# A change to a kernel

A Trainium2 kernel in Tile. Each change is traced through the code before it is run; then its result is given, and at the end why.

## The inputs

From the reference program:

~~~python
D_MODEL = 2048
BATCH = 1
SEQ = 256
DEPTH = 1
NSA_HEADS = 8
NSA_GROUPS = 2
NSA_HPG = NSA_HEADS // NSA_GROUPS
NSA_HD = 128
CMP_LEN = 32
CMP_STRIDE = 16
CMP_HID = 256
SLC_LEN = 64
SLC_TOPK = 16
WINDOW = 512
Q_BLOCK = 128
ML_HEADS = 4
ML_DQK = 128
ML_DV = 256
ML_CHUNK = 64
ML_CONV = 4
D_FF = 5632
FFN_CONV = 3
ALPHA = (2 * DEPTH) ** 0.25
BETA = (8 * DEPTH) ** -0.25
LN_EPS = 1e-5
NEG_INF = -1e30
IN_SIZES = (NSA_HEADS * NSA_HD, 3 * 2 * NSA_GROUPS * NSA_HD, 3 * NSA_HEADS,
            2 * ML_HEADS * ML_DQK, ML_HEADS * ML_DV, 2 * ML_HEADS, ML_HEADS * ML_DV, 2 * D_MODEL)
IN_COLS = (NSA_HEADS * NSA_HD + 3 * 2 * NSA_GROUPS * NSA_HD + 3 * NSA_HEADS
           + 2 * ML_HEADS * ML_DQK + ML_HEADS * ML_DV + 2 * ML_HEADS + ML_HEADS * ML_DV + 2 * D_MODEL)
kernel_name = "nsa_mlstm_convffn_hybrid"
_drawn_inputs = setup_inputs
def setup_inputs(seed: int = 0) -> dict:
    key = jax.random.key(seed)
    ks = jax.random.split(key, 24)
    def nrm(k, shape, scale):
        return jax.random.normal(k, shape, jnp.float32) * scale
    d = D_MODEL
    ml_qk_w = 2 * ML_HEADS * ML_DQK
    f_bias = jnp.linspace(3.0, 6.0, ML_HEADS)[None, :] + nrm(ks[9], (DEPTH, ML_HEADS), 0.1)
    i_bias = nrm(ks[10], (DEPTH, ML_HEADS), 0.1)
    return {
        "x": nrm(ks[0], (BATCH, SEQ, d), 1.0),
        "c": nrm(ks[1], (BATCH, d), 1.0),
        "w_ada": nrm(ks[2], (DEPTH, d, 6 * d), d ** -0.5),
        "b_ada": nrm(ks[3], (DEPTH, 6 * d), 0.01),
        "w_in": nrm(ks[4], (DEPTH, d, IN_COLS), d ** -0.5),
        "cmp_pe": nrm(ks[5], (DEPTH, 2, CMP_LEN, NSA_HD), 0.02),
        "cmp_w1": nrm(ks[6], (DEPTH, 2, CMP_LEN * NSA_HD, CMP_HID), (CMP_LEN * NSA_HD) ** -0.5),
        "cmp_w2": nrm(ks[7], (DEPTH, 2, CMP_HID, NSA_HD), CMP_HID ** -0.5),
        "ml_conv_w": nrm(ks[8], (DEPTH, ML_CONV, ml_qk_w), ML_CONV ** -0.5),
        "ml_conv_b": nrm(ks[11], (DEPTH, ml_qk_w), 0.01),
        "ml_gate_b": jnp.concatenate([i_bias, f_bias], axis=-1),
        "ml_norm_g": 1.0 + nrm(ks[12], (DEPTH, ML_HEADS * ML_DV), 0.02),
        "w_br_nsa": nrm(ks[13], (DEPTH, NSA_HEADS * NSA_HD, d), (NSA_HEADS * NSA_HD) ** -0.5),
        "w_br_ml": nrm(ks[14], (DEPTH, ML_HEADS * ML_DV, d), (ML_HEADS * ML_DV) ** -0.5),
        "w_o": nrm(ks[15], (DEPTH, d, d), BETA * d ** -0.5),
        "w_up": nrm(ks[16], (DEPTH, d, 2 * D_FF), d ** -0.5),
        "ffn_conv_w": nrm(ks[17], (DEPTH, FFN_CONV, D_FF), FFN_CONV ** -0.5),
        "ffn_conv_b": nrm(ks[18], (DEPTH, D_FF), 0.01),
        "w_down": nrm(ks[19], (DEPTH, D_FF, d), BETA * D_FF ** -0.5),
        "ln_g": 1.0 + nrm(ks[20], (DEPTH, 2, d), 0.02),
        "ln_b": nrm(ks[21], (DEPTH, 2, d), 0.01),
    }
def setup_inputs(seed=0):
    import zlib
    import numpy as np
    out = dict(_drawn_inputs(seed))
    spreads = {}
    factors = {'b_ada': 6.782,
     'cmp_pe': 198.59,
     'ml_conv_b': 23.334,
     'ml_norm_g': 92.963,
     'ffn_conv_b': 22.893,
     'ln_b': 3.865}
    for name, (base, spread) in spreads.items():
        noise = np.random.default_rng([zlib.crc32(name.encode()), seed]).standard_normal(out[name].shape)
        drawn = base * np.exp(spread * noise) if base else spread * noise
        out[name] = __import__('jax').numpy.asarray(drawn.astype(out[name].dtype))
    for name, factor in factors.items():
        out[name] = (out[name] * factor).astype(out[name].dtype)
    return out
~~~

## The kernel

This version passes the check below. Parts that the changes do not touch are left out, as marked.

~~~python
from contextlib import ExitStack
import concourse.bass as bass
import concourse.tile as tile
from concourse import mybir
from concourse._compat import with_exitstack
F32 = mybir.dt.float32
F32R = mybir.dt.float32r
AF = mybir.ActivationFunctionType
ALU = mybir.AluOpType
AX = mybir.AxisListType
PSUM = bass.MemoryType.PSUM
P = 128
S = 256
D = 2048
KD = D // P
H, G, HPG, HD = 8, 2, 4, 128
NCMP = 15
CMP_LEN, CMP_STRIDE = 32, 16
MH, MDV = 4, 256
DFF = 5632
KF = DFF // P
ALPHA = 2 ** 0.25
EPS = 1e-5
NEG = -1e30
SCALE = HD ** -0.5
# ... lines 26 to 40 stand in the diff
PTV = 2
YA = 2
ACOLS = 2596
AW = 392
A_MO, A_G, A_IF, A_V, A_MV = 0, 1024, 1048, 1056, 1568
C_ID, C_U, C_CADD, C_C01, C_SEL, C_ONE, C_N = 0, 128, 256, 288, 320, 352, 360
(R_C, R_BADA, R_CW, R_CB, R_PE, R_NG, R_N) = (0, 16, 112, 144, 152, 216, 224)
R_FB, R_FN = 3 * KF, 4 * KF
@with_exitstack
def build(ctx: ExitStack, tc: tile.TileContext, d, out, dbg=None):
# ... lines 51 to 55 left out
    p0 = ctx.enter_context(tc.tile_pool(name="p0", bufs=1))
    wp = ctx.enter_context(tc.tile_pool(name="wp", bufs=1))
    psm = ctx.enter_context(tc.tile_pool(name="psm", bufs=4, space=PSUM))
    psa = ctx.enter_context(tc.tile_pool(name="psa", bufs=4, space=PSUM))
# ... lines 60 to 65 left out
    st0 = p0.tile([P, 4, 6], F32, name="st_0", tag="st", bufs=2)
    msk = p0.tile([P, P], F32, name="msk", tag="t2", bufs=NT2)
    xt = p0.tile([P, 2, D], F32, name="xt", tag="t16")
    ident = cst[:, C_ID:C_ID + P]
    upper = cst[:, C_U:C_U + P]
    ones = cst[:, C_ONE:C_ONE + 1].to_broadcast([P, P])
    sel4 = cst[:, C_SEL:C_SEL + 32]
# ... lines 73 to 78 stand in the diff
        return pool.tile([P, 512], dt, name=name, tag="b")
    def load(src):
        n = src.shape[-1]
# ... lines 82 to 88 stand in the diff
    def halves(off=0, offl=None):
        wh = wp.tile([P, 1024 + OFFN], F32R, name="wh", tag="wh", bufs=WB[1])[:, off:off + 1024]
        wl = wp.tile([P, 1024 + OFFN], F32R, name="wl", tag="wl", bufs=WB[2])
        offl = off if offl is None else offl
        return wh, wl[:, offl:offl + 1024]
    def load_split(src, off=0, offl=None):
# ... lines 95 to 102 stand in the diff
        nc.vector.tensor_sub(lo, t, hi)
    def mm_b(ps, wh, wl, i, xt, k, start, stop):
        a, b = wh[:, i * P:(i + 1) * P], wl[:, i * P:(i + 1) * P]
        mm(ps, a, xt[:, k, 0, :], start, False)
        mm(ps, a, xt[:, k, 1, :], False, False)
        mm(ps, b, xt[:, k, 0, :], False, stop)
    def mm_a(ps, xt, k, t, wh, wl, start, stop):
# ... lines 110 to 116 stand in the diff
        nc.scalar.activation(s, var, AF.Sqrt, bias=epsc)
        nc.vector.tensor_scalar(v, var, EPS, -0.5, op0=ALU.add, op1=ALU.mult)
        yield
        nc.vector.reciprocal(s, s)
        yield
        if n == 1:
            nc.vector.scalar_tensor_tensor(q, s, v, s, op0=ALU.mult, op1=ALU.mult)
# ... lines 124 to 126 left out
        yield
        nc.vector.scalar_tensor_tensor(out_ap, q, 1.5, s, op0=ALU.add, op1=ALU.mult)
        yield
    def rstd(var, out_ap, n, nm):
        for _ in rstd_steps(var, out_ap, n, nm):
            pass
    cs = t2([P, KD], "cs")
# ... lines 134 to 136 left out
    def load_x(t, c):
        nc.sync.dma_start(xt[:, t, c:c + 1024], d["x"][t * P:(t + 1) * P, c:c + 1024])
    def condition():
# ... lines 140 to 142 left out
        for i in range(4):
            ps = bank(psm, "ps_c")
            for j in range(4):
                nc.tensor.transpose(ps[:, j * P:(j + 1) * P],
                                    cs[:, 4 * i + j:4 * i + j + 1].to_broadcast([P, P]), ident)
            nc.scalar.copy(crow[:, i * 512:(i + 1) * 512], ps)
    def row_sum(t, m, k, i):
        return nc.vector.scalar_tensor_tensor(
            t, t, 1.0, crow[:, i * 1024:(i + 1) * 1024], op0=ALU.mult, op1=ALU.mult,
            accum_out=parts[:, row(m), k, i:i + 1])
    def summed(m, n, k0, k1):
        o, v = modc[:, m:m + n, k0:k1], parts[:, row(m):row(m) + n, k0:k1, :]
        nc.vector.tensor_add(o, v[:, :, :, 0], v[:, :, :, 1])
        nc.vector.tensor_add(o, o, bada[:, m:m + n, k0:k1])
    def ada_chunk(m, k):
        for i in range(2):
            t = load(d["w_ada"][(m * KD + k) * 2 + i])
            def products(t=t, i=i):
                ins = row_sum(t, m, k, i)
                if lows:
                    behind(ins, lows[-1])
            yield products
    def ada_cols(m, n, k0, k1, then=None):
        for k in range(k0, k1):
            for i in range(n):
                for j, products in enumerate(ada_chunk(m + i, k)):
                    if (k, i, j) != (k1 - 1, n - 1, 1):
                        yield products
        def last():
            products()
            summed(m, n, k0, k1)
            if then:
                then()
        yield last
    def ada_rows(m, dst, c):
        yield from ada_cols(m, 1, 8 * c, 8 * c + 8)
        for _ in range(YA):
            yield
        for i in range(2):
            k = 8 * c + 4 * i
            ps = bank(psa, "ps_adar")
            for j in range(4):
                nc.tensor.transpose(ps[:, j * P:(j + 1) * P],
                                    modc[:, m, k + j:k + j + 1].to_broadcast([P, P]), ident)
# ... lines 187 to 192 left out
    class Ticker:
# ... lines 194 to 201 left out
        def tick(self, n):
            self.flush()
            self.credit = self.credit + n if self.q else 0.0
            while self.credit >= 1 and self.q:
                self.credit -= 1
                try:
                    f = next(self.q[0])
                    if f:
                        self.late.append(f)
                except StopIteration:
                    self.q.pop(0)
                    self.credit += 1
        def until(self, ready):
            self.flush()
            while not ready():
                f = next(self.q[0])
                if f:
                    f()
        def drain(self):
            self.flush()
            while self.q:
                run_all(self.q.pop(0))
# ... lines 224 to 226 left out
    pg = gst.enter_context(tc.tile_pool(name="pg", bufs=1))
    def big(name, offset=0):
        t = p0.tile([P, 2 * KD * S + OFFN], F32R, name=name, tag="hT")[:, offset:offset + 2 * KD * S]
        return t.rearrange("p (k a b) -> p k a b", k=KD, a=2)
    hT = big("hT")
    nT = pg.tile([P, KD, S], F32, name="nT", tag="u16")
# ... lines 233 to 237 left out
    def nmr(mv):
        nc.vector.tensor_scalar(mv[:, 1:2], mv[:, 0:1], mv[:, 2:3], -1.0, op0=ALU.mult, op1=ALU.mult)
    def ln_start(st, nm):
        mv = p0.tile([P, 3], F32, name="mv_" + nm, tag="mv", bufs=4)
        nc.vector.bn_aggr(mv[:, 0:2], st)
        steps = rstd_steps(mv[:, 1:2], mv[:, 2:3], 1, nm)
        next(steps)
        return mv, steps
    def ln_aggr(st, nm):
        mv, steps = ln_start(st, nm)
        for _ in steps:
# ... lines 249 to 251 left out
    def normalise(c):
        for t in range(2):
            v = xt[:, t, c * 512:(c + 1) * 512]
            nc.scalar.activation(v, v, AF.Identity, bias=mvx[t][:, 1:2], scale=mvx[t][:, 2:3])
    def turn(p):
        ps = bank(psa, "ps_nT")
        for i in range(2):
            for t in range(2):
# ... lines 260 to 278 stand in the diff
        moded[0] = k1
    def ada_mod(k0, k1):
        while k0 < k1:
            k = k0 + 1 if k1 - k0 < 3 else k0 + 2
            yield from ada_cols(0, 2, k0, k, lambda k0=k0, k=k: modulate_in(k0, k))
            k0 = k
    gates0 = pg.tile([P, OFFN + 2 * NU0 * 512], F32, name="gates0", tag="gates0")[:, OFFN:]
    gates0 = gates0.rearrange("p (u t n) -> p u t n", u=NU0, t=2)
    ast = ExitStack()
    pa = ast.enter_context(tc.tile_pool(name="pa", bufs=1))
    identr = pa.tile([P, P], F32R, name="identr")
    maskr = pa.tile([P, P], F32R, name="maskr")
    accC = pa.tile([P, 4, S], F32, name="accC", tag="c4")
    KT = pa.tile([P, G, 2, 2, P], F32, name="KT")
    accQ = pa.tile([P, H, S], F32, name="accQ")
    MV1 = MDV + 1
    accM = pa.tile([P, 8, S], F32, name="accM", tag="m8")
# ... lines 296 to 298 left out
    def conv():
        for b in range(8):
            cw = lambda j: prm[:, R_CW + 4 * b + j:R_CW + 4 * b + j + 1]
            y = t2([P, S], "cvt")
            nc.scalar.activation(y, accM[:, b, :], AF.Identity, bias=prm[:, R_CB + b:R_CB + b + 1],
                                 scale=cw(3))
            for j in (2, 1, 0):
                sh = 3 - j
                nc.vector.scalar_tensor_tensor(y[:, sh:], accM[:, b, :S - sh], cw(j), y[:, sh:],
                                               op0=ALU.mult, op1=ALU.add)
            nc.scalar.activation(accM[:, b, :], y, AF.Silu)
    kcT = pa.tile([P, 2, 16], F32, name="kcT")
    vcm = pa.tile([16, 2, P], F32, name="vcm")
    def compress():
        gTs = []
        w2t = t2([P, 2, 2, P], "w2t")
        nc.sync.dma_start(w2t, d["cmp_w2"].rearrange("p (a b c) -> p a b c", a=2, b=2))
        for kv in range(2):
# ... lines 317 to 325 left out
            ps = bank(psa, "ps_hid")
            for i in range(8):
                t = load(d["cmp_w1"][kv * 8 + i])
                for l in range(4):
                    mm(ps[32 * l:32 * l + 32, :256],
                       xe[:, 4 * i + l, :, :].rearrange("p g n -> p (g n)"),
                       t[:, l * 256:(l + 1) * 256], i == 0, i == 7)
                yield
            hp = t2([P, 256], "hp")
            nc.vector.tensor_copy(hp, ps[:, :256])
            ps = bank(psa, "ps_hs")
            for ho in range(2):
                mm(ps[:, ho * 32:(ho + 1) * 32], hp[:, ho * P:(ho + 1) * P], sel4, True, True)
            gt = pa.tile([P, 2, 32], F32, name="gT%d" % kv)
            nc.scalar.activation(gt, ps[:, :64].rearrange("p (a b) -> p a b", a=2), AF.Gelu_apprx_tanh)
            gTs.append(gt)
        ps = bank(psa, "ps_kc")
        for ho in range(2):
            mm(ps[:, :32], w2t[:, 0, ho, :], gTs[0][:, ho, :], ho == 0, ho == 1)
        nc.vector.tensor_copy(kcT, ps[:, :32].rearrange("p (a b) -> p a b", a=2))
        ps = bank(psa, "ps_vc")
        for g in range(2):
            for ho in range(2):
                mm(ps[:16, g * P:(g + 1) * P], gTs[1][:, ho, g * 16:(g + 1) * 16], w2t[:, 1, ho, :],
                   ho == 0, ho == 1)
        nc.vector.tensor_copy(vcm, ps[:16, :2 * P].rearrange("p (a b) -> p a b", a=2))
    def dest_b(i):
# ... lines 353 to 356 left out
        if i < 8:
            return accQ[:, 2 * i - 8:2 * i - 6, :], None
        return accM[:, 2 * i - 16:2 * i - 14, :], None
    def keep_a(gi, c, pss):
        aw = AW if c < 4 else 512
        for t in range(2):
            dst, src = projA[:, t, c * AW:(c + 1) * AW], pss[t][:, :aw]
            if c >= 4:
                dst = mv1[:, t, 2 * c - 8:2 * c - 6, :MDV]
                src = src.rearrange("p (h v) -> p h v", v=MDV)
            if gi == 0:
                nc.scalar.copy(dst, src)
            else:
                nc.vector.tensor_add(dst, src, dst)
    def begin():
        kn = GROUPS[0]
        items = [it for k in range(kn) for it in [(k, m, i) for m in range(2) for i in range(2)] + [(k,)]]
        tiles = []
        def fetch(n):
            for _ in range(n):
                if len(tiles) < len(items):
                    it = items[len(tiles)]
                    tiles.append(load(d["w_in_v"][it[0]] if len(it) == 1 else
                                      d["w_ada"][(it[1] * KD + it[0]) * 2 + it[2]]))
        used = [0]
        def use():
            it, t = items[used[0]], tiles[used[0]]
            used[0] += 1
            if len(it) == 3:
                row_sum(t, it[1], it[0], it[2])
                fetch(1)
                return None
            wh, wl = halves()
            nc.scalar.copy(wh, t)
            def low():
                nc.vector.tensor_sub(wl, t, wh)
                fetch(1)
            return wh, wl, low
        def stats(t, c):
# ... lines 396 to 414 stand in the diff
        stats(1, 1)
        for _ in steps:
            pass
        nmr(mv)
        stats(1, 2)
        stats(1, 3)
        mv, steps = ln_start(st[1], "x1")
        mvx.append(mv)
        use()
# ... lines 424 to 472 stand in the diff
    gb = pa.tile([P, 8], F32, name="gb")
    nc.sync.dma_start(gb, d["ml_gate_b"][0:1, :].to_broadcast([P, 8]))
    gif = pa.tile([P, 2, 8], F32, name="gif")
    sm = pa.tile([P, 8, 2, 4], F32, name="sm")
    lf, mn, fc, uc, mc, em, den, rr = [sm[:, i] for i in range(8)]
    sc8 = pa.tile([P, 3, 16], F32, name="sc8")
    cadd = cst[:, C_CADD:C_CADD + 32].rearrange("p (t n) -> p t n", t=2)
    c01 = cst[:, C_C01:C_C01 + 32].rearrange("p (t n) -> p t n", t=2)
    def gate_steps(misc):
        mT, nT4 = misc[0:4, 0, :], misc[0:4, 2:4, :].rearrange("p a b -> p (a b)")
        Pc = misc[:, 1, :].rearrange("p (t h n) -> p t h n", t=2, h=H)
        Pf = Pc.rearrange("p t h n -> p (t h) n")
# ... lines 485 to 487 left out
        nc.vector.scalar_tensor_tensor(lf, gif[:, :, 4:8], -1.0, gif[:, :, 4:8], op0=ALU.mult, op1=ALU.min)
        nc.scalar.activation(lf, lf, AF.Exp)
        nc.scalar.activation(lf, lf, AF.Ln, bias=1.0)
        nc.vector.tensor_sub(lf, mn, lf)
        nc.scalar.activation(gsig, projA[:, :, A_G:A_G + 24], AF.Sigmoid)
        nc.scalar.activation(so, so, AF.Sigmoid)
        yield
        ps = bank(psa, "ps_F")
        mm(ps[:, 0:4], upper, lf[:, 0, :], True, True)
        mm(ps[:, 4:8], ones, lf[:, 0, :], True, False)
        mm(ps[:, 4:8], upper, lf[:, 1, :], False, True)
# ... lines 499 to 510 stand in the diff
        nc.scalar.activation(Pf, Pf, AF.Exp, scale=SCALE)
        nc.vector.tensor_reduce(sc8[:, 1, :], Pf, axis=AX.X, op=ALU.add)
        nc.vector.reciprocal(sc8[:, 1, :], sc8[:, 1, :])
        nc.vector.tensor_mul(sc8[:, 2, :].rearrange("p (t h) -> p t h", t=2),
# ... lines 515 to 535 stand in the diff
        while True:
            wh, wl = load_split(src[next(tiles)][:, :width * per], off)
            work()
            for i in range(per):
                yield wh[:, i * width:(i + 1) * width], wl[:, i * width:(i + 1) * width]
    wb, wa, wv = (stream(d[n], w, p, o, f) for n, w, p, o, f in (
        ("w_in_b", P, 8, OFFB, 0), ("w_in_a", AW, 2, 0, 0), ("w_in_v", 512, 2, 0, GROUPS[0])))
# ... lines 543 to 549 stand in the diff
                return
            comp.clear()
            tk.tick(rate[0])
        if nxt:
            if gi:
                v = [bank(psm, "ps_a%d" % i) for i in range(4)]
                for k in range(k0, k0 + kn):
                    tk.until(lambda: moded[0] > k)
                    for c in range(2):
                        wh, wl = next(wv)
                        for t in range(2):
                            mm_a(v[2 * c + t], hT, k, t, wh, wl, k == k0, k == k0 + kn - 1)
                for c in range(2):
                    keep_a(gi, 4 + c, v[2 * c:2 * c + 2])
            tk.add(ada_mod(k0 + kn, k0 + kn + GROUPS[gi + 1]))
            rate[0] = SUMS[gi][0]
        for b in range(NBLK):
            if b % 2 == 0:
                ps = bank(psa if nxt and b % 4 == 0 else psm, "ps_b")
# ... lines 569 to 574 stand in the diff
                       else ps.rearrange("p (a b) -> p a b", a=2))
                if gi == 0:
                    nc.scalar.copy(dst, src)
                else:
                    nc.vector.tensor_add(dst, src, dst)
                if not nxt and b == 3:
                    comp.append(compress())
                    tk.add(ada_cols(3, 2, 0, KD))
                if not nxt and b == NBLK - 1:
                    conv()
        if nxt:
            rate[0] = SUMS[gi][1]
        for c in range(4 if nxt else 6):
            pss = [bank(psm, "ps_a%d" % t) for t in range(2)]
            aw = AW if c < 4 else 512
            for k in range(k0, k0 + kn):
# ... lines 591 to 597 stand in the diff
                if c == 2:
                    while comp:
                        work()
                    misc = pa.tile([P, 4, S], F32, name="misc", tag="c4")
                    steps = gate_steps(misc)
                    next(steps)
        k0 += kn
        if gi == len(GROUPS) - 2:
            tk.drain()
    dump("hT", hT.bitcast(F32))
    dump("accC", accC)
    dump("accQ", accQ)
    dump("projA", projA)
    def rows_gen(w, i0, tiles, xT, nm):
        pss = [bank(psm, "ps_%s%d" % (nm, t)) for t in range(2)]
        for i in range(tiles):
            wh, wl = load_split(w[i0 + i])
            for j in range(2):
                k = 2 * i + j
                for t in range(2):
                    mm_a(pss[t], xT, k, t, wh[:, j * 512:(j + 1) * 512], wl[:, j * 512:(j + 1) * 512],
                         k == 0, k == 2 * tiles - 1)
            yield
        yield pss
    def rows(w, i0, tiles, xT, rate, nm):
        for pss in rows_gen(w, i0, tiles, xT, nm):
            if pss is None:
                tk.tick(rate)
        return pss
    held = {}
    def fill_gen():
        for u in range(NU0 + NU1):
            for pss in rows_gen(d["w_mg"], u * 8, 8, hT, "mg"):
                if pss is None:
                    yield
            if u < NU0:
                for t in range(2):
                    nc.scalar.copy(gates0[:, u, t, :], pss[t])
            else:
                held[u] = pss
    filler = fill_gen()
    def fill(n):
        for _ in range(n):
            if next(filler, 1) is None:
                tk.tick(RATES[0])
    y_nsaT = pg.tile([P, H, 2, S], F32R, name="y_nsaT", tag="u16")
# ... lines 644 to 653 stand in the diff
        nm = pa.tile([P, 4, 2], F32, name="nm", tag="nm", bufs=2)
        mr = maskr[:, None, :]
        for b in range(2 if t == 0 else 4):
            ps = bank(psa, "ps_s")
            hs = (2 * b, 2 * b + 1) if t == 0 else (b,)
            for i, hh in enumerate(hs):
                h = g * HPG + hh
                n = 256 * (t + 1)
                q = accQ[:, h, t * P:(t + 1) * P]
                mm(ps[:, i * 256:i * 256 + n], q,
                   KT[:, g, 0:t + 1].rearrange("p t w k -> p (t w k)"), True, False)
                o = ps[:, i * 256 + n - 256:i * 256 + n]
                mm(o.rearrange("p (w k) -> p w k", w=2), identr, mr.to_broadcast([P, 2, P]), False, True)
            pt = t2([P, 2, 2, P], "pt")
            Pt.append(pt)
# ... lines 669 to 675 left out
            nc.vector.tensor_scalar(nmb, nmb, -SCALE, None, op0=ALU.mult)
            if t == 0:
                for i in range(2):
                    for w in range(2):
                        nc.scalar.activation(pt[:, i, w, :], src[:, i, w, :], AF.Exp,
                                             bias=nm[:, 2 * b + i, w:w + 1], scale=SCALE,
                                             accum_out=l8[:, 2 * b + i, w:w + 1])
            else:
                for w in range(2):
                    nc.scalar.activation(pt[:, :, w, :], src[:, :, w, :], AF.Exp,
                                         bias=nm[:, b, w:w + 1], scale=SCALE,
                                         accum_out=l8[:, b, w:w + 1])
        nc.vector.reciprocal(l8, l8)
        nc.vector.tensor_mul(l8, l8, gview[:, t, g * HPG:(g + 1) * HPG, 1:3])
        for b, pt in enumerate(Pt):
            if b % PTV == 0:
                if t == 0:
                    sc = l8[:, 2 * b:2 * b + 2, :, None].to_broadcast([P, 2, 2, P])
                else:
                    sc = l8[:, b, None, :, None].to_broadcast([P, 2, 2, P])
                nc.vector.tensor_tensor(pt, pt, sc, op=ALU.mult)
                continue
# ... lines 698 to 707 stand in the diff
        blocks = [(tt, w) for tt in range(t + 1) for w in range(2)] + [None]
        late = None
        for i, blk in enumerate(blocks):
            n = P if blk else 16
            ps = bank(psa, "ps_pT")
            for hh in range(HPG):
                if blk is None:
                    src = Pc[:, t, g * HPG + hh, :]
                else:
                    src = Pt[hh // 2][:, hh % 2, blk[1], :] if t == 0 else Pt[hh][:, blk[0], blk[1], :]
                nc.tensor.transpose(ps[:n, hh * P:(hh + 1) * P], src, ident)
            pT = t2([P, 512], "pT")
# ... lines 720 to 724 left out
            late = lambda v=v, pT=pT, n=n, i=i: mm(psy, v, pT[:n], i == 0, i == len(blocks) - 1)
            yield
        late()
        src = psy.rearrange("p (h k) -> p h k", h=HPG)
        hi = y_nsaT[:, g * HPG:(g + 1) * HPG, 0, t * P:(t + 1) * P]
        nc.scalar.copy(hi, src)
        nc.vector.tensor_sub(y_nsaT[:, g * HPG:(g + 1) * HPG, 1, t * P:(t + 1) * P], src, hi)
    stm = pa.tile([P, MH, 2, 6], F32, name="stm")
    mvm = pa.tile([P, MH, 2, 2], F32, name="mvm")
    def ml_weights(h):
        ps = bank(psa, "ps_w")
        mm(ps[:, :384], ident[0:4, h:h + 1].to_broadcast([4, P]), nT4[:, :384], True, False)
        mm(ps.rearrange("p (a b) -> p a b", a=2)[:, :, :P], maskr,
           identr[:, None, :].to_broadcast([P, 2, P]), False, True)
        W = t2([P, 384], "W%d" % h)
        nc.scalar.activation(W[:, :256], ps[:, :256], AF.Exp, bias=uc[:, 0, h:h + 1])
        nc.scalar.activation(W[:, 256:384], ps[:, 256:384], AF.Exp, bias=uc[:, 1, h:h + 1])
        ps = bank(psa, "ps_S")
        mm(ps[:, 0:256], accM[:, 4 + h, 0:P], accM[:, h, :], True, True)
        mm(ps[:, 256:384], accM[:, 4 + h, P:S], accM[:, h, P:S], True, True)
        nc.vector.scalar_tensor_tensor(W, ps[:, :384], SCALE, W, op0=ALU.mult, op1=ALU.mult)
        return W
    def ml_num(h, W):
        pn = [bank(psa, "ps_n") for _ in range(2)]
        mm(pn[0][:, :MV1], W[:, 0:P], mv1[:, 0, h], True, True)
        mm(pn[1][:, :MV1], W[:, P:2 * P], mv1[:, 0, h], True, False)
        mm(pn[1][:, :MV1], W[:, 2 * P:3 * P], mv1[:, 1, h], False, True)
        for t in range(2):
            nc.scalar.copy(num[:, h, t], pn[t][:, :MDV])
            nc.vector.tensor_copy(den[:, t, h:h + 1], pn[t][:, MDV:MV1])
        for t in range(2):
            nc.vector.bn_stats(stm[:, h, t, :], num[:, h, t, :])
            nc.vector.bn_aggr(mvm[:, h, t, :], stm[:, h, t, :])
    def ml_norm():
        nc.vector.scalar_tensor_tensor(rr, den, -1.0, den, op0=ALU.mult, op1=ALU.max)
        nc.vector.tensor_tensor(rr, rr, em, op=ALU.max)
        nc.vector.reciprocal(rr, rr)
        vr = pa.tile([P, 2, 4], F32, name="vr")
        rs = pa.tile([P, 2, 4], F32, name="rs2")
        nc.vector.tensor_mul(vr, rr, rr)
        nc.vector.tensor_mul(vr, vr, mvm[:, :, :, 1].rearrange("p h t -> p t h"))
        rstd(vr.rearrange("p t h -> p (t h)"), rs.rearrange("p t h -> p (t h)"), 8, "ml")
# ... lines 767 to 778 stand in the diff
            for t in range(2):
                nc.tensor.transpose(ps[:, (2 * c + t) * P:(2 * c + t + 1) * P],
                                    num[:, h, t, c * P:(c + 1) * P], ident)
        for c in range(2):
            ng = prm[:, R_NG + 2 * h + c:R_NG + 2 * h + c + 1]
            src, hi = ps[:, c * S:(c + 1) * S], y_mlT[:, 2 * h + c, 0, :]
            nc.scalar.activation(hi, src, AF.Copy, scale=ng)
            nc.vector.scalar_tensor_tensor(y_mlT[:, 2 * h + c, 1, :], src, ng, hi,
                                           op0=ALU.mult, op1=ALU.subtract)
    Ws, Pts = [], {}
    def probs(g, t):
        Pts[g, t] = nsa_probs(g, t)
    def outs(g, t):
# ... lines 792 to 801 stand in the diff
        probs(0, 0)
        fill(2)
        num = pa.tile([P, MH, 2, MDV], F32, name="num", tag="m8")
        for h in range(MH):
# ... lines 806 to 826 stand in the diff
    dump("y_mlT", y_mlT.bitcast(F32))
    ast.close()
    mst = ExitStack()
    pm = mst.enter_context(tc.tile_pool(name="pm", bufs=1))
    g1 = pm.tile([P, D], F32, name="g1")
    for c in (1, 0):
        tk.add(ada_rows(2, g1, c), True)
    mgT = pm.tile([P, KD, 2, S], F32R, name="mgT")
    def turn_merged(c, tmps):
        for t in range(2):
            ps = bank(psa, "ps_mT")
            for i in range(4):
                nc.tensor.transpose(ps[:, i * P:(i + 1) * P], tmps[t][:, i * P:(i + 1) * P], ident)
            src = ps.rearrange("p (i s) -> p i s", i=4)
            hi, lo = [mgT[:, 4 * c:4 * c + 4, h, t * P:(t + 1) * P] for h in range(2)]
            nc.scalar.copy(hi, src)
            nc.vector.tensor_sub(lo, src, hi)
    def sigmoids(dst, src):
        for t in range(2):
            nc.scalar.activation(dst[t], src[t], AF.Sigmoid)
        return dst
    gts = ExitStack()
    pgt = gts.enter_context(tc.tile_pool(name="pgt", bufs=1))
    def gate_tiles():
        return [pgt.tile([P, 512], F32, name="gt", tag="gt", bufs=6) for _ in range(2)]
# ... lines 852 to 854 left out
    for c in MORD:
        both = []
        for kind, yT in ((1, y_mlT), (0, y_nsaT)):
# ... lines 858 to 863 left out
            else:
                gt = gate_tiles()
                sigmoids(gt, rows(d["w_mg"], u * 8, 8, hT, RATES[1], "mg"))
# ... lines 867 to 872 left out
            both.append(gt)
# ... lines 874 to 879 left out
    def load_x():
        for t in range(2):
            nc.sync.dma_start(xz[:, t, :], d["x"][t * P:(t + 1) * P, :])
    def load_ln(dst, i):
        nc.sync.dma_start(dst[:, 0, :], d["ln_g"][i:i + 1, :].to_broadcast([P, D]))
        nc.sync.dma_start(dst[:, 1, :], d["ln_b"][i:i + 1, :].to_broadcast([P, D]))
    def residual_steps(ps, t, c0, cn, grow, first, st):
        tmp = t2([P, 512], "zt")[:, :cn]
        z = xz[:, t, c0:c0 + cn]
        nc.vector.tensor_mul(tmp, ps[:, :cn], grow[:, c0:c0 + cn])
        yield
        if first:
            nc.vector.scalar_tensor_tensor(z, z, ALPHA, tmp, op0=ALU.mult, op1=ALU.add)
        else:
            nc.vector.tensor_add(z, z, tmp)
        yield
# ... lines 896 to 901 left out
        for _ in g:
# ... lines 903 to 905 left out
    def proj_rows(xT, kn, w, base, grow, first, st, hold, rate, nm, hooks=(), defer=False):
        n = 0
        hooks = dict(hooks)
        for c in range(3):
            pss = [bank(psm, "ps_%s%d" % (nm, t)) for t in range(2)]
            for i in range(kn // 2):
                wh, wl = load_split(w[base + n])
# ... lines 913 to 924 left out
        for c in range(2):
            c0 = 1536 + 256 * c
            pss = [bank(psm, "ps_%s%d" % (nm, t)) for t in range(2)]
            for k0 in range(0, kn, 4):
                m = min(4, kn - k0)
                keep = hold(c, k0, m) if hold else None
                if keep:
                    t_ = load(w[base + n])
                    wh, wl = keep
                    v = t_[:, :m * 256].rearrange("p (k n) -> p k n", k=m)
                    split_into(v, wh, wl)
                else:
                    wh, wl = load_split(w[base + n], OFFA)
                    wh, wl = (x[:, :m * 256].rearrange("p (k n) -> p k n", k=m) for x in (wh, wl))
# ... lines 939 to 975 left out
    def merged():
        turn_late()
        gts.close()
        pools.append(pxs.enter_context(tc.tile_pool(name="px", bufs=1)))
    fins = proj_rows(mgT, KD, d["w_o"], 0, g1, True, st, hold_o, RATES[2], "o",
                     ((2, merged), (4, load_x), (12, lambda: load_ln(lnr, 0)), (22, tk.drain)), True)
# ... lines 982 to 1025 left out
        nc.scalar.activation(junk, z, AF.Square, bias=sq[:, 8:9], accum_out=sq[:, 4 + n:5 + n])
# ... lines 1027 to 1054 left out
    def modulate(t, g):
        tmp = t2([P, 4, P], "hm")
        for ps, k0, n, on in turned[t, g]:
            for i in range(n):
                k = k0 + i
                src, dst = ps[:, i * P:(i + 1) * P], tmp[:, k % 4, :]
# ... lines 1061 to 1063 left out
                else:
                    nc.scalar.activation(dst, src, AF.Identity, bias=modc[:, 3, k:k + 1],
                                         scale=modc[:, 4, k:k + 1])
# ... lines 1067 to 1069 left out
    def low(t, g):
        o = h2T[:, 4 * g:4 * g + 4, :, t * P:(t + 1) * P]
        nc.vector.tensor_sub(o[:, :, 1, :], turned.pop((t, g)), o[:, :, 0, :])
# ... lines 1073 to 1077 left out
        for _ in range(n):
            mm(b[:, :P], zero[:, :P], zero[:, :P], False, False)
    with tc.manual_schedule(engines={mybir.EngineType.DVE, mybir.EngineType.Activation,
# ... lines 1081 to 1175 left out
        for i in range(4, 6):
            wl = wp.tile([P, 1024 + OFFN], F32R, name="wl", tag="wl", bufs=WB[2])
# ... lines 1178 to 1193 left out
    def up(j, value=None):
        ps = bank(psm, "ps_up")
        for b in range(2) if value is None else (1,):
            for hf in range(2):
                wh, wl = load_split(d["w_up"][j * 4 + b * 2 + hf], *PLACE)
# ... lines 1199 to 1206 left out
        nc.scalar.activation(av, a, AF.Identity, bias=ffn[:, R_FB + j:R_FB + j + 1], scale=fw(2))
# ... lines 1208 to 1246 left out
    scale = t2([P, P], "scale")
    with tc.manual_schedule(engines={mybir.EngineType.DVE, mybir.EngineType.Activation}):
        run(fins[1]())
        mv, steps = ln_start(st3[1], "o1")
# ... lines 1251 to 1288 left out
def pack(inputs):
# ... lines 1290 to 1311 left out
    fc = np.zeros((P, R_FN), np.float32)
# ... lines 1313 to 1331 left out
    k0 = 0
    for kn in GROUPS:
# ... lines 1334 to 1372 left out
~~~

## The check

Each version is built for the chip and then run in the instruction-level simulator with its race detector on. The run must end, and the outputs must be finite and agree with the reference within bounds. A version can fail by a data race, a semaphore race, a deadlock, NaN or inf, wrong values, a read of memory that it has not written, or a refusal by the build. The simulator fills memory that was never written with NaN and refuses most reads of bytes that still belong to an earlier tile. Tile gives a tile its slot at its first write; tiles of one tag take their slots in the order in which the code first writes them, while other ready work may be reordered; a deadlock over slots is found when the kernel is built.

## Change 1, to the kernel above

~~~diff
--- before.py
+++ after.py
@@ -26,15 +26,15 @@
 NBLK = 24
 NDOWN = 3 * 11 + 2 * 6
 NEV = 100
-GROUPS = (3, 4, 5, 4)
+GROUPS = (2, 4, 5, 5)
 GR1 = 1.0
-SUMS = ((1.0, 0.8), (0.9, 0.7), (0.7, 0.6))
+SUMS = ((1.15, 0.85, 0), (0.95, 0.75, 1.5), (0.85, 0.8, 1.0))
 UR = 0.5
 NT2 = 8
 RATES = (1.0, 0.7, 0.55)
 WB = (7, 4, 4)
 NU0, NU1 = 4, 1
-WARM = (6, 6, 8)
+WARM = (20, 8)
 OFFB, OFFA, OFFN = 16, 48, 64
 PLACE = (16, 48)
 MORD = (0, 2, 1, 3)
@@ -73,6 +73,7 @@
     qsel = cst[:, C_SEL:C_SEL + 1]
     def mm(o, lhsT, rhs, start, stop):
         return nc.tensor.matmul(o, lhsT, rhs, start=start, stop=stop)
+    between = []
     def t2(shape, name, dt=F32):
         return p0.tile(shape, dt, name=name, tag="t2", bufs=NT2)
     def bank(pool, name, dt=F32):
@@ -82,7 +83,7 @@
         t = wp.tile([P, 1024], F32, name="w", tag="w", bufs=WB[0])
         nc.sync.dma_start(t[:, :n], src)
         return t
-    lows = []
+    lows, after = [], []
     def behind(ins, other):
         tc.add_manual_dep(ins.ins, other.ins.name, mybir.DependencyInfo(
             mybir.DependencyClass.NoSync, mybir.DependencyReason.DATA), reason="order")
@@ -95,8 +96,11 @@
         n = src.shape[-1]
         t = load(src)
         wh, wl = halves(off, offl)
-        nc.scalar.copy(wh[:, :n], t[:, :n])
+        hi = nc.scalar.copy(wh[:, :n], t[:, :n])
         lows.append(nc.vector.tensor_sub(wl[:, :n], t[:, :n], wh[:, :n]))
+        if after:
+            behind(hi, after[0])
+            behind(lows[-1], after[1])
         return wh, wl
     def split_into(t, hi, lo):
         nc.scalar.copy(hi, t)
@@ -110,7 +114,10 @@
         xh, xl = xt[:, k, 0, t * P:(t + 1) * P], xt[:, k, 1, t * P:(t + 1) * P]
         mm(ps, xh, wh, start, False)
         mm(ps, xh, wl, False, False)
-        return mm(ps, xl, wh, False, stop)
+        ins = mm(ps, xl, wh, False, stop)
+        if between:
+            behind(between.pop(0)(), ins)
+        return ins
     def rstd_steps(var, out_ap, n, nm):
         t = p0.tile([P, 3, 8], F32, name="rs_" + nm, tag="rs", bufs=4)
         v, s, q = t[:, 0, :n], t[:, 1, :n], t[:, 2, :n]
@@ -260,19 +267,21 @@
                 k = 2 * p + i
                 nc.tensor.transpose(ps[:, (2 * i + t) * P:(2 * i + t + 1) * P],
                                     xt[:, t, k * P:(k + 1) * P], ident)
-        nc.scalar.copy(nT[:, 2 * p:2 * p + 2, :], ps.rearrange("p (a b) -> p a b", a=2))
+        ins = nc.scalar.copy(nT[:, 2 * p:2 * p + 2, :], ps.rearrange("p (a b) -> p a b", a=2))
+        if after:
+            behind(ins, after[0])
     def warm(n):
         ps = bank(psa, "ps_warm")
         for _ in range(n):
             nc.tensor.matmul(ps.rearrange("p (a b) -> p a b", a=4), identr,
                              identr[:, None, :].to_broadcast([P, 4, P]), start=True, stop=True)
-    moded = [0]
+    moded, low_hi = [0], [None]
     def modulated(k0, k1):
         tmp = t2([P, 2, S], "hm")[:, :k1 - k0, :]
         for k in range(k0, k1):
             nc.scalar.activation(tmp[:, k - k0, :], nT[:, k, :], AF.Identity,
                                  bias=modc[:, 0, k:k + 1], scale=modc[:, 1, k:k + 1])
-        nc.scalar.copy(hT[:, k0:k1, 0, :], tmp)
+        low_hi[0] = nc.scalar.copy(hT[:, k0:k1, 0, :], tmp)
         return lambda: nc.vector.tensor_sub(hT[:, k0:k1, 1, :], tmp, hT[:, k0:k1, 0, :])
     def modulate_in(k0, k1):
         modulated(k0, k1)()
@@ -396,19 +405,18 @@
             nc.vector.bn_stats(st[t][:, c, :], xt[:, t, c * 512:(c + 1) * 512])
         st = [p0.tile([P, 4, 6], F32, name="st_x%d" % t, tag="st", bufs=2) for t in range(2)]
         nc.sync.dma_start(prm, d["prm"])
-        load_x(0, 0)
         nc.sync.dma_start(cst, d["cst"])
-        for t, c in ((0, 1024), (1, 0), (1, 1024)):
-            load_x(t, c)
+        for t in range(2):
+            for c in (0, 1024):
+                load_x(t, c)
         fetch(4)
         nc.sync.dma_start(msk, d["msk"])
         fetch(WB[0] - 4)
         condition()
-        stats(0, 0)
-        stats(0, 1)
         nc.vector.tensor_copy(identr, ident)
-        stats(0, 2)
-        stats(0, 3)
+        warm(WARM[0])
+        for c in range(4):
+            stats(0, c)
         mv, steps = ln_start(st[0], "x0")
         mvx.append(mv)
         stats(1, 0)
@@ -424,49 +432,46 @@
         for _ in steps:
             pass
         nmr(mv)
-        for c in range(1):
-            normalise(c)
-        for p in range(2):
-            turn(p)
-        warm(WARM[0])
+        normalise(0)
+        turn(0)
+        warm(WARM[1])
         for _ in range(3):
             use()
         v = [bank(psm, "ps_a%d" % i) for i in range(4)]
-        for k in range(kn):
-            summed(0, 2, k, k + 1)
-            if k == 0:
-                nc.vector.tensor_copy(maskr, msk)
-            low = modulated(k, k + 1)
-            last = k == kn - 1
-            wh, wl, low_w = use()
-            if not last:
-                use()
-            else:
-                low_w()
-            low()
-            if not last:
-                use()
-                low_w()
+        def products(k, wh, wl):
             for c in range(2):
                 for t in range(2):
                     mm_a(v[2 * c + t], hT, k, t, wh[:, c * 512:(c + 1) * 512], wl[:, c * 512:(c + 1) * 512],
-                         k == 0, last)
-            if not last:
-                normalise(1 + k)
-                for p in (2 + 2 * k, 3 + 2 * k):
-                    turn(p)
-                warm(WARM[1 + k])
-                for _ in range(2):
-                    use()
+                         k == 0, k == kn - 1)
+        summed(0, 2, 0, 1)
+        low = modulated(0, 1)
+        wh, wl, low_w = use()
+        use()
+        low()
+        use()
+        low_w()
+        products(0, wh, wl)
+        normalise(1)
+        normalise(2)
+        use()
+        use()
+        nc.vector.tensor_copy(maskr, msk)
+        summed(0, 2, 1, 2)
+        wh, wl, low_w = use()
+        low = modulated(1, 2)
+        low_w()
+        after.extend((low_hi[0], low()))
+        products(1, wh, wl)
+        normalise(3)
         for c in range(2):
             keep_a(0, 4 + c, v[2 * c:2 * c + 2])
-        normalise(3)
-        for p in (6, 7):
-            turn(p)
         moded[0] = kn
     E = mybir.EngineType
     with tc.manual_schedule(engines={E.PE, E.DVE, E.Activation, E.SP}):
         begin()
+    turn(1)
+    for p in range(2, 8):
+        turn(p)
     gsig = pa.tile([P, 2, 24], F32, name="gsig")
     gview = gsig.rearrange("p t (h b) -> p t h b", b=3)
     so = projA[:, :, A_MO:A_MO + 1024]
@@ -499,12 +504,29 @@
         nc.vector.tensor_copy(fc, ps[:, :8].rearrange("p (a b) -> p a b", a=2))
         nc.vector.tensor_sub(uc, gif[:, :, 0:4], fc)
         yield
-        ps = bank(psa, "ps_sc")
+        pc = bank(psa, "ps_sc")
         for t in range(2):
             for h in range(H):
-                mm(ps[:, (t * H + h) * 16:(t * H + h + 1) * 16], accQ[:, h, t * P:(t + 1) * P],
-                   kcT[:, h // HPG, :], True, True)
-        nc.vector.tensor_tensor(Pc, ps[:, :256].rearrange("p (t h n) -> p t h n", t=2, h=H),
+                between.append(lambda t=t, h=h: mm(
+                    pc[:, (t * H + h) * 16:(t * H + h + 1) * 16], accQ[:, h, t * P:(t + 1) * P],
+                    kcT[:, h // HPG, :], True, True))
+        yield
+        ps = bank(psa, "ps_uT")
+        for t in range(2):
+            nc.tensor.transpose(ps[:4, t * P:(t + 1) * P], uc[:, t, :], ident)
+        uT = t2([4, S], "uT")
+        nc.vector.tensor_copy(uT, ps[:4, :S])
+        nc.vector.tensor_tensor_scan(mT, uT, uT, 0.0, op0=ALU.max, op1=ALU.max)
+        yield
+        ps = bank(psa, "ps_mc")
+        for t in range(2):
+            nc.tensor.transpose(ps[:, t * 4:(t + 1) * 4], mT[:, t * P:(t + 1) * P], ident[:4, :4])
+        nc.vector.tensor_add(mc, fc, ps[:, :8].rearrange("p (a b) -> p a b", a=2))
+        nc.scalar.activation(em, mc, AF.Exp, scale=-1.0)
+        nc.vector.tensor_scalar(nT4[:, :S], mT, -1.0, None, op0=ALU.mult)
+        nc.vector.tensor_scalar(nT4[:, S:S + P], mT[:, P:], -1.0, None, op0=ALU.mult)
+        yield
+        nc.vector.tensor_tensor(Pc, pc[:, :256].rearrange("p (t h n) -> p t h n", t=2, h=H),
                                 cadd[:, :, None, :].to_broadcast([P, 2, H, 16]), op=ALU.add)
         nc.vector.tensor_reduce(sc8[:, 0, :], Pf, axis=AX.X, op=ALU.max)
         nc.vector.tensor_tensor(Pf, Pf, sc8[:, 0, :, None].to_broadcast([P, 16, 16]), op=ALU.subtract)
@@ -515,21 +537,6 @@
                              sc8[:, 1, :].rearrange("p (t h) -> p t h", t=2), gview[:, :, :, 0])
         nc.vector.tensor_tensor(Pc, Pc, c01[:, :, None, :].to_broadcast([P, 2, H, 16]), op=ALU.mult)
         nc.vector.tensor_tensor(Pf, Pf, sc8[:, 2, :, None].to_broadcast([P, 16, 16]), op=ALU.mult)
-        yield
-        ps = bank(psa, "ps_uT")
-        for t in range(2):
-            nc.tensor.transpose(ps[:4, t * P:(t + 1) * P], uc[:, t, :], ident)
-        uT = t2([4, S], "uT")
-        nc.vector.tensor_copy(uT, ps[:4, :S])
-        nc.vector.tensor_tensor_scan(mT, uT, uT, 0.0, op0=ALU.max, op1=ALU.max)
-        yield
-        ps = bank(psa, "ps_mc")
-        for t in range(2):
-            nc.tensor.transpose(ps[:, t * 4:(t + 1) * 4], mT[:, t * P:(t + 1) * P], ident[:4, :4])
-        nc.vector.tensor_add(mc, fc, ps[:, :8].rearrange("p (a b) -> p a b", a=2))
-        nc.scalar.activation(em, mc, AF.Exp, scale=-1.0)
-        nc.vector.tensor_scalar(nT4[:, :S], mT, -1.0, None, op0=ALU.mult)
-        nc.vector.tensor_scalar(nT4[:, S:S + P], mT[:, P:], -1.0, None, op0=ALU.mult)
         yield
     def stream(src, width, per, off=0, first=0):
         tiles = iter(range(first, src.shape[0]))
@@ -543,7 +550,7 @@
     k0 = 0
     for gi, kn in enumerate(GROUPS):
         nxt = gi < len(GROUPS) - 1
-        rate = [GR1]
+        rate = [SUMS[gi][2] if gi < len(SUMS) else GR1]
         comp = []
         def work():
             if comp and next(comp[0], 1) is None:
@@ -569,6 +576,8 @@
             for k in range(k0, k0 + kn):
                 wh, wl = next(wb)
                 mm_b(ps[:, (b % 2) * S:(b % 2 + 1) * S], wh, wl, 0, hT, k, k == k0, k == k0 + kn - 1)
+            if b == 7:
+                del after[:]
             if b % 2 == 1:
                 dst, kind = dest_b(b // 2)
                 src = (ps.rearrange("p (w t k) -> p w t k", w=2, t=2) if kind
@@ -591,7 +600,7 @@
                 wh, wl = next(wa if c < 4 else wv)
                 for t in range(2):
                     mm_a(pss[t][:, :aw], hT, k, t, wh, wl, k == k0, k == k0 + kn - 1)
-                if not nxt and c in (3, 4) and (k - k0) % 2:
+                if not nxt and (c, k) == (3, k0 + 1):
                     next(steps)
             keep_a(gi, c, pss)
             if not nxt:
@@ -644,10 +653,10 @@
     y_mlT = p0.tile([P, 8, 2, S], F32R, name="y_mlT", tag="t16")
     nT4 = misc[0:4, 2:4, :].rearrange("p a b -> p (a b)")
     Pc = misc[:, 1, :].rearrange("p (t h n) -> p t h n", t=2, h=H)
-    nev = [0]
+    nev, done = [0], [None, None]
     def evac(dst, src):
         nev[0] += 1
-        (nc.vector.tensor_copy if nev[0] % NEV == 0 else nc.scalar.copy)(dst, src)
+        done[0] = (nc.vector.tensor_copy if nev[0] % NEV == 0 else nc.scalar.copy)(dst, src)
     def nsa_probs(g, t):
         Pt = []
         l8 = pa.tile([P, 4, 2], F32, name="l8", tag="l8", bufs=2)
@@ -698,10 +707,11 @@
             for w in range(2):
                 if t == 0:
                     for i in range(2):
-                        nc.scalar.activation(pt[:, i, w, :], pt[:, i, w, :], AF.Copy,
-                                             scale=l8[:, 2 * b + i, w:w + 1])
+                        done[1] = nc.scalar.activation(pt[:, i, w, :], pt[:, i, w, :], AF.Copy,
+                                                       scale=l8[:, 2 * b + i, w:w + 1])
                 else:
-                    nc.scalar.activation(pt[:, :, w, :], pt[:, :, w, :], AF.Copy, scale=l8[:, b, w:w + 1])
+                    done[1] = nc.scalar.activation(pt[:, :, w, :], pt[:, :, w, :], AF.Copy,
+                                                   scale=l8[:, b, w:w + 1])
         return Pt
     def nsa_out(g, t, Pt):
         psy = bank(psa, "ps_y")
@@ -767,12 +777,13 @@
         nc.vector.tensor_mul(rs, rs, rr)
         nc.vector.scalar_tensor_tensor(vr, rs, -1.0, mvm[:, :, :, 0].rearrange("p h t -> p t h"),
                                        op0=ALU.mult, op1=ALU.mult)
-        for h in range(MH):
+        def head(h, other):
             for t in range(2):
-                nc.scalar.activation(num[:, h, t, :], num[:, h, t, :], AF.Identity,
-                                     bias=vr[:, t, h:h + 1], scale=rs[:, t, h:h + 1])
+                behind(nc.scalar.activation(num[:, h, t, :], num[:, h, t, :], AF.Identity,
+                                            bias=vr[:, t, h:h + 1], scale=rs[:, t, h:h + 1]), other)
                 nc.vector.tensor_mul(num[:, h, t, :], num[:, h, t, :],
                                      so[:, t, h * MDV:(h + 1) * MDV])
+        return head
     def ml_out(h):
         ps = bank(psa, "ps_yT")
         for c in range(2):
@@ -792,10 +803,14 @@
         for _ in nsa_out(g, t, Pts.pop((g, t))):
             fill(1)
     with tc.manual_schedule(engines={mybir.EngineType.PE}):
+        next(steps)
+        fill(1)
+        next(steps)
         fill(2)
+        next(steps)
+        fill(1)
         for _ in steps:
             pass
-        fill(2)
         for h in range(MH):
             Ws.append(ml_weights(h))
             fill(1)
@@ -806,21 +821,28 @@
             ml_num(h, Ws[h])
             if h % 2:
                 fill(h // 2 + 1)
-        ml_norm()
+        head = ml_norm()
         probs(0, 1)
         fill(3)
         outs(0, 0)
+        for h in range(2):
+            head(h, done[0])
         probs(1, 0)
         fill(2)
+        for h in range(2, 4):
+            head(h, done[1])
         outs(0, 1)
-        for h in range(2):
-            ml_out(h)
+        fill(1)
         probs(1, 1)
-        fill(2)
+        fill(1)
+        ml_out(0)
+        fill(1)
+        ml_out(1)
         outs(1, 0)
-        for h in range(2, 4):
-            ml_out(h)
-        fill(2)
+        fill(1)
+        ml_out(2)
+        fill(1)
+        ml_out(3)
         outs(1, 1)
         fill(8 * (NU0 + NU1))
     dump("y_nsaT", y_nsaT.bitcast(F32))
~~~

### Trace

**1. The hunks in order.**
- Constants: `GROUPS` (2,4,5,5), `SUMS` gains a third column, `WARM` has two entries.
- `between` list. `mm_a` keeps its last matmul and may issue one queued matmul behind it.
- `after` list. `load_split` adds ordering edges to the `wh` copy (ACT) and the `wl` subtract (DVE).
- `turn` adds an edge, and `modulated` saves its hi copy in `low_hi`.
- `begin`: DMA order, a 20-matmul warm on a psa bank, the k loop written out for two k, `maskr` copied later. `turn(1)` to `turn(7)` move outside the manual schedule.
- `gate_steps`: score matmuls queued, bank `pc` (psa), and the softmax on `Pc` moved last.
- Main loop: rate, `del after[:]`, and one `next(steps)` instead of several.
- `evac` and the probs save instructions in `done`. `ml_norm` returns `head`. The order in the PE-manual block changes.

**2. Group sums.** 2+4+5+5 = 16 = `KD`. The k0 values are 0, 2, 6, 11. `w_in_b` is used in 24·kn blocks at 8 per tile: 6, 12, 15, 15 tiles, total 48, all whole. `w_in_a` is used in 4·kn blocks at 2 per tile: 4, 8, 10, 10. `w_in_v` starts at tile `GROUPS[0]` = 2. Groups 1 and 2 take one tile per k. The last group takes 10 blocks c-major, 5 tiles, and 2+4+5+5 = 16. With kn = 5 its third tile holds (c4, k15) and (c5, k11). Does the host packing do the same? It iterates `for kn in GROUPS:`, but its body is left out. The stream needs a flat order, and the verdict does not rest on guessing otherwise.

**3. `begin` items.** With kn = 2 the items are 0–3 (row sums k=0), 4 (w, k=0), 5–8 (row sums k=1), 9 (w, k=1). `fetch(4)` and `fetch(3)` load 0–6 into 7 slots of tag w. One `use()` follows `ln_start(st[1], "x1")`, and the loop of three completes 0–3. Then `wh, wl, low_w = use()` takes item 4, a tuple of length 1, so it returns three values. Two `use()` take 5 and 6, two more take 7 and 8, and the next unpacking takes item 9. Items 7, 8, 9 are fetched after uses 0, 1, 2, whose slots those row sums free. Later fetches find the list exhausted. The unpacking matches.

**4. Operands of the two k.** `summed(0, 2, 0, 1)` follows items 0–3, and `summed(0, 2, 1, 2)` follows items 5–8. `modulated(0,1)` and `modulated(1,2)` read `nT` k 0 and 1, both written by `turn(0)` from `xt` columns 0–255, normalised by `normalise(0)`. `low()` and `low_w()` both precede `products(0, ...)`. For k=1, `low_w()` and then `low()` inside `after.extend` precede `products(1, ...)`. Accumulation starts at `k == 0` and stops at `k == kn - 1` = 1 in four psm banks, one group each. The four `ps_c` banks are read by copies before reuse, so the psm count holds.

**5. `warm(20)` and `maskr`.** Is `identr` written before the PE reads it? `tensor_copy(identr, ident)` stands one line earlier and `cst` is loaded earlier still. Each warm matmul has start and stop true, in one psa bank, `ps_warm`. `msk` holds a t2 slot until the `maskr` copy. Printed t2 tiles up to there are `msk`, `cs` and one `hm`, against 8 slots. The first printed `maskr` readers are in probs and `ml_weights`, much later.

**6. Turns outside.** `normalise` has run for chunks 0 to 3 in `begin`. `turn(1..7)` then reads k 2–15 and writes `nT` k 2–15. The first further reader of `nT` is `ada_mod(2, 6)`, added after. `nT` has every k written once.

**7. Edges from `after`.** `after[0]` is the ACT copy in `modulated(1,2)`, `after[1]` the DVE subtract returned by `low()`. `hi` and the turn copy are ACT, `lows[-1]` is DVE, so each edge joins instructions of one engine and points back to one already traced in `begin`. No cycle can close through them, since nothing in `begin` waits for work traced later, neither for data nor for a slot. `del after[:]` at b = 7 ends it.

**8. Ticker.** gi=0 adds `ada_mod(2,6)`, split 2–4, 4–5, 5–6. gi=1 adds 6–8, 8–10, 10–11. gi=2 adds 11–13, 13–15, 15–16. All fit the two-wide `hm`. Can `until` meet an exhausted `q[0]`? After `until` for k=5 the generator sits at its last yield. The `wv` load of k=5 that follows ticks at 1.5, catches `StopIteration` and pops it before a new one is appended; the following b and a streams tick at 0.95 over 12 loads. Group 0's leftover belongs to the generator itself. Group 3 has no `until`, but `tk.drain()` at gi = 2 finishes `ada_mod(11,16)`. Rate `SUMS[0][2]` = 0 is used only before it is overwritten. At 1.5, a tick issues at most two loads into 7 slots, whose products flush at the next `until`.

**9. `gate_steps` positions.** Segments end at yields: A (sigmoids), B (`uc`), C (queue), D (uT), E (mc), F (softmax). In the last group c==2 calls A and (3, k0+1) calls B, once, since k0 = 11 is unchanged inside the c loop. In the PE block the first `next` queues 2·8 = 16 closures.

One `fill(1)` issues j 2 × t 2 = 4 `mm_a` calls, each popping one. The sequence is 4 after C, 8 after D (`fill(2)`), 4 after E: 16. The filler is at i = 0–3 of its first unit, so no trip is short. The drain `for _ in steps` then reads `pc[:, :256]`, 16 regions of 16 columns, all written and traced before. Had one been missing, the add would read unwritten PSUM; the count closes it.

**10. PSUM rules for `pc`.** Each score matmul has start and stop true on its own columns. The Trainium skill's PSUM page says that `first_mm` clears the written bits of the whole bank and not its data. No group accumulates in `pc`, and `mm_a` accumulates in psm banks. So interleaving harms neither. The banks live in psa are `pc`, `ps_uT` and `ps_mc` in turn, three of four. The lambdas bind t and h by default arguments. `kcT` and `accQ` are complete: `while comp: work()` runs before segment A for `kcT`, and the b loop that writes `accQ` ends before the c loop.

**11. Reordered data.** Segment D reads `uc` from B and writes `mT`. E reads `mT` and `fc`, then writes `nT4` and `em`. F needs `gview` from A and writes `Pc` (`misc[:, 1]`), disjoint from `mT` (`misc[0:4, 0]`) and `nT4` (`misc[0:4, 2:4]`). `ml_weights` and `outs` come after all.

**12. `head` and `done`.** `done[1]` is set in `probs` at odd b (PTV = 2), also for `probs(1, 0)` with b = 1. `done[0]` is set by `evac`. Its calls are in left-out lines of `nsa_out`, apparently three in `outs(0, 0)`; `nev` is far from 100, so the instruction is a ScalarE copy. The heads' activations are ScalarE too. Could a cycle form? The evacuation depends on transposes of Pt and `Pc`, never on `num`, and `ml_out(0)` comes later in PE order. Heads 0–1 and 2–3 all precede `ml_out(0)`, so every transpose reads normalised `num`.

**13. t2 slots in the PE block.** Four W plus two Pt make 6. After the W are freed, Pt(0,0) and Pt(0,1) make 6. Freed pairs give 4+2 = 6, then 2+4 = 6, leaving 2 for pT. `ml_out` uses none. The fills stand near 39 of 40 before `fill(8 * (NU0 + NU1))`, and that call ends the filler, leaving `held` set.

**14. Weighing.** No certain fault was found. The riskiest new access is the softmax read of `pc`, closed by 4+8+4 pops against 16 closures. The remaining risks are the unseen packing of an odd last group and the unseen `evac` calls. The forecast is that the check is passed.

Verdict before the run: it passes the check (chance of passing: 84 in 100).

### Result

The version passed the check. It also gave the right result on a Trainium2 chip.

## Why change 1 passed

A near version read memory that it had not written, or went out of bounds:

~~~text
RuntimeError: Attempt to read data for sbuf tensor identr_87 (id: 18) accessed memory that's uninitialized
~~~

From that version to this one (the hunks that bear on the fault; 8 others are left out):

~~~diff
--- before.py
+++ after.py
@@ -271,5 +276,5 @@
             nc.tensor.matmul(ps.rearrange("p (a b) -> p a b", a=4), identr,
                              identr[:, None, :].to_broadcast([P, 4, P]), start=True, stop=True)
-    moded = [0]
+    moded, low_hi = [0], [None]
     def modulated(k0, k1):
         tmp = t2([P, 2, S], "hm")[:, :k1 - k0, :]
@@ -409,6 +414,6 @@
         fetch(WB[0] - 4)
         condition()
+        nc.vector.tensor_copy(identr, ident)
         warm(WARM[0])
-        nc.vector.tensor_copy(identr, ident)
         for c in range(4):
             stats(0, c)
~~~

The easiest place to break was the new early `warm(WARM[0])` in `begin`. Its 20 matmuls take `identr` as both operands, and `identr` has one printed writer, `nc.vector.tensor_copy(identr, ident)`. In the kernel before the change that copy stood between the `stats` calls, well ahead of the first `warm`. Moving a warm-up forward to just after `condition()` removes that margin, so the copy must now be written above it.

The near version wrote `warm(WARM[0])` first and the copy second. Dependencies are taken from the order in which the code writes the accesses, so the matmuls had no earlier write to wait for. The message names `identr_87` as uninitialized; the reading instruction is not named, and is likely the first of the 20 matmuls. Swapping the two lines gives the read its writer. The rule comes from the message and the code order.

The 8 other differing hunks are left out, so what they change is not shown; the printed `low_hi` line does not touch `identr`. The second delicate place, the scores in `pc`, holds because four `mm_a` calls per `fill(1)` give 4+8+4 = 16 pops for 16 closures before the softmax reads them.

The trace in hindsight. One detail is found false: step 8 has the b and a streams of group 1 tick at 0.95, but only the b stream does, over its 12 loads; the a stream ticks at `SUMS[1][1]`, 0.75. Its conclusion stands, since the `wv` load of k=5 has already popped the generator.

Step 5 decided the case that the near version exposes: it asked whether `identr` is written before the PE reads it and closed that on the copy one line earlier. Step 14 ranked `pc` as riskier; step 9's count of 16 pops holds on recount, as does step 13's 39 fills: 23 direct plus 16 from `outs` (3+5+3+5).

Step 2 (host packing), step 8 (the left-out `Ticker` lines), step 9 (left-out lines of `gate_steps`) and step 12 (`evac` calls, "apparently three") rested on unseen lines. The pass settles that packing and those calls work for this kernel.

To carry over. When a warm-up or other filler matmul is moved earlier, check that the write of each operand it reads still stands above it in the code, since a write below it gives the read nothing to wait for.
